# A change to a kernel

A Trainium2 kernel in raw Bass. Each change is traced through the code before it is run; then its result is given, and at the end why.

## The inputs

From the reference program:

~~~python
D_MODEL = 1024
BATCH = 1
SEQ = 256
DEPTH = 1
HEAD_DIM = 64
NSA_HEADS = 8
NSA_GROUPS = 2
NSA_REP = NSA_HEADS // NSA_GROUPS
CMP_BLOCK = 32
CMP_STRIDE = 16
CMP_HIDDEN = 256
SEL_BLOCK = 64
SEL_TOPK = 16
NSA_WINDOW = 512
NSA_QBLOCK = 128
SWA_HEADS = 8
SWA_KV_HEADS = 2
SWA_REP = SWA_HEADS // SWA_KV_HEADS
SWA_WINDOW = 128
SWA_QBLOCK = 128
D_FF = 4 * D_MODEL
NUM_BUCKETS = 32
MAX_DISTANCE = 1024
N_BIAS_HEADS = NSA_HEADS + SWA_HEADS
RMS_EPS = 1e-6
NSA_Q_DIM = NSA_HEADS * HEAD_DIM
NSA_KV_DIM = NSA_GROUPS * HEAD_DIM
SWA_Q_DIM = SWA_HEADS * HEAD_DIM
SWA_KV_DIM = SWA_KV_HEADS * HEAD_DIM
IN_SIZES = (NSA_Q_DIM,) + (NSA_KV_DIM,) * 6 + (3 * NSA_HEADS, SWA_Q_DIM, SWA_KV_DIM, SWA_KV_DIM, D_MODEL, D_MODEL)
IN_DIM = int(sum(IN_SIZES))
IN_OFFSETS = tuple(int(o) for o in np.cumsum(IN_SIZES)[:-1])
EPS = 1e-6
POOL_WINDOWS = (2, 4, 8, 16)
POOL_GROUPS = 4
POOL_WIDTH = D_MODEL // 2
POOL_GROUP_DIM = POOL_WIDTH // POOL_GROUPS
DN_HEADS = 8
CONV_WIDTH = 4
def setup_inputs(seed=0):
    out = dict(first_inputs(seed))
    for name, value in second_inputs(seed + 1).items():
        if name != "x":
            out[name + "_2"] = value
    return out
def setup_inputs(seed=0):
    import zlib
    import numpy as np
    out = dict(_drawn_inputs(seed))
    spreads = {}
    factors = {'attn_sinks': 6.288, 'dn_norm_w_2': 4.043, 'ffn_norm_w_2': 2.957}
    for name, (base, spread) in spreads.items():
        noise = np.random.default_rng([zlib.crc32(name.encode()), seed]).standard_normal(out[name].shape)
        drawn = base * np.exp(spread * noise) if base else spread * noise
        out[name] = jnp.asarray(drawn.astype(out[name].dtype))
    for name, factor in factors.items():
        out[name] = (out[name] * factor).astype(out[name].dtype)
    return out
~~~

## The kernel

This version passes the check below. Parts that the changes do not touch are left out, as marked.

~~~python
import concourse.bass as bass
from concourse import mybir
from contextlib import ExitStack
T = 256
D = 1024
UNITS = 457
class Sem:
    def __init__(self, handle):
        self.handle = handle
        self.value = 0
    def add(self, n):
        self.value += n
        return (self, self.value)
class Lane:
    def __init__(self, sem):
        self.sem = sem
        self.queue = []
        self.passed = {}
    def wait(self, *after):
        for a in after:
# ... lines 21 to 26 left out
            if self.passed.get(id(sem), 0) < value:
                self.passed[id(sem)] = value
                self.queue.append(lambda e, s=sem, v=value: e.wait_ge(s.handle, v))
    def do(self, fn, after=(), signal=True):
# ... lines 31 to 43 left out
class Vec(Lane):
    def tt(self, out, in0, in1, op, *after):
        return self.do(lambda e: e.tensor_tensor(out, in0, in1, op), after)
    def ts(self, out, in0, s1, s2, op0, op1, *after):
        if s2 is None:
            return self.do(lambda e: e.tensor_scalar(out, in0, s1, None, op0), after)
        return self.do(lambda e: e.tensor_scalar(out, in0, s1, s2, op0, op1), after)
    def stt(self, out, in0, s, in1, op0, op1, *after):
        return self.do(lambda e: e.scalar_tensor_tensor(out, in0, s, in1, op0, op1), after)
# ... lines 53 to 58 left out
    def reduce(self, out, in_, op, *after):
        return self.do(lambda e: e.tensor_reduce(out, in_, mybir.AxisListType.X, op), after)
class Act(Lane):
    def act(self, out, in_, func, *after, **kw):
        return self.do(lambda e: e.activation(out, in_, func, **kw), after)
class Pe(Lane):
    def mm(self, out, lhsT, rhs, start, stop, *after, signal=False):
        return self.do(lambda e: e.matmul(out, lhsT, rhs, start=start, stop=stop, skip_group_check=True),
                       after, signal)
    def tr(self, out, in_, ident, *after, signal=False):
        return self.do(lambda e: e.transpose(out, in_, ident), after, signal)
def program(nc, I, out, tap=None):
# ... lines 71 to 75 left out
    RR, RW = 4, 3
    LS = RW - 1
    LD = LS + RR
    ctx = ExitStack()
    with ctx:
        sb = lambda name, shape, dt: ctx.enter_context(nc.sbuf_tensor(name, shape, dt))
        sem = lambda name: Sem(ctx.enter_context(nc.semaphore(name)))
# ... lines 83 to 86 left out
        XH = sb("xh", [128, 8, T], F32R)
        XL = sb("xl", [128, 8, T], F32R)
# ... lines 89 to 91 left out
        WH = sb("wh", [128, RW, 1024], F32R)
        WL = sb("wl", [128, RW, 1024], F32R)
        ident = sb("ident", [128, 128], F32)
        ones = sb("ones", [128, 128], F32)
        misc = sb("misc", [128, 1412], F32)
        ET = misc[:, 0:512].rearrange("p (n t) -> p n t", n=2)
# ... lines 98 to 103 stand in the diff
        banks = [ctx.enter_context(nc.psum_tensor(f"bank{i}", [128, 512], F32)) for i in range(8)]
        idle = [[] for _ in range(8)]
        class Arena:
            def __init__(self, at, end):
                self.at, self.end = at, end
            def take(self, n, m=None):
                a = big[:, self.at:self.at + n]
                self.at += n
                assert self.at <= self.end, (self.at, self.end)
                return a if m is None else a.rearrange("p (a b) -> p a b", b=m)
        def take_bank(i):
            free = idle[i]
            assert free is not None, f"bank {i} is in use"
            idle[i] = None
            return banks[i], free
        def quad(x):
            return x[:, :].rearrange("p (a b) -> p a b", b=128)
        def flat(x):
            return x.rearrange("p a b -> p (a b)")
# ... lines 123 to 125 left out
        ones_ready = dve.memset(ones[:, :], 1.0)
        act.act(misc[:, 0:1], ones[:, 0:1], AF.Copy, ones_ready)
        COL = {}
        n = 0
        for name, w in (("mix_pre", 8), ("mix_post", 8), ("mlp_pre", 8), ("mlp_post", 8), ("mix2", 8), ("ffn", 8),
                        ("pool_scale", 4), ("conv", 96), ("dn", 1), ("eps", 1), ("mhalf", 1), ("bd", 8)):
            COL[name] = cols[:, n:n + w]
            n += w
        EPS = COL["eps"]
        MHALF = COL["mhalf"]
        EPS_ = 1e-6
        BD = COL["bd"]
# ... lines 138 to 143 stand in the diff
            def fetch(self, upto):
                while self.got < min(upto, UNITS) and (self.got < RR or self.got - RR in self.lo):
                    v = self.got
                    self.load[v] = []
                    for w in self.cuts(v):
                        s = self.load_sem[v % RR] if w.stop == 1024 else self.early[v]
                        self.load[v].append(sp.dma(raw[:, v % RR, w], I["wst"][v][:, w], s, self.lo.get(v - RR)))
                    self.got += 1
            def split(self, upto):
                while self.cut < min(upto, UNITS) and (self.cut < RW or self.cut - RW in self.done):
                    v = self.cut
                    w_free = self.done.get(v - RW)
                    self.hi[v], self.lo[v] = [], []
                    for n, w in enumerate(self.cuts(v)):
                        x, h = raw[:, v % RR, w], WH[:, v % RW, w]
                        self.hi[v].append(act.act(h, x, AF.Copy, self.load[v][n], w_free))
                        self.lo[v].append(dve.tt(WL[:, v % RW, w], x, h.bitcast(F32), ALU.subtract, self.load[v][n],
                                                 self.hi[v][n], w_free))
                    self.cut += 1
            def cuts(self, v):
                return [slice(0, 512), slice(512, 1024)] if v < 2 else [slice(0, 1024)]
            def take(self):
# ... lines 166 to 172 stand in the diff
                return v, WH[:, v % RW, :], WL[:, v % RW, :], self.hi[v], self.lo[v]
        st = Stream()
        sides = []
        soon = []
        pending = []
# ... lines 178 to 193 left out
        def unit(parts, evac, hooks=None, at=0):
            n = 0
            if at == 0:
                run_soon()
                flush()
            for _ in parts:
# ... lines 200 to 202 left out
                if n == at:
# ... lines 204 to 210 left out
            pending.append(evac)
# ... lines 212 to 215 left out
        def main_bank():
            which, at = mains
# ... lines 218 to 222 left out
        def gs(k):
# ... lines 224 to 226 left out
        def products(outs, free, x, ready, nk=8, k0=0, first=True, last=True, end=None):
            v, wh, wl, h_ok, l_ok = st.take()
# ... lines 229 to 242 left out
        def two_products(oa, ob, free, x, ready, end):
            two = [(o, st.take()) for o in (oa, ob)]
            for k in range(8):
                xh, xl = x(k)
                c = slice(k * 128, k * 128 + 128)
                for o, (v, wh, wl, h_ok, l_ok) in two:
                    if v < 2:
                        h_ok, l_ok = h_ok[k // 4], l_ok[k // 4]
                    pe.mm(o, wh[:, c], xh, k == 0, False, free, h_ok, high(ready[k]))
                    pe.mm(o, wh[:, c], xl, False, False, ready[k])
                    t = pe.mm(o, wl[:, c], xh, False, k == 7, l_ok, signal=k == 7)
                    if t:
                        st.done[v] = t
# ... lines 256 to 258 left out
        def tile(evac, x, ready, **kw):
            i = main_bank()
            b, free = take_bank(i)
            end = {}
            def ev():
                idle[i] = [evac(b[:, 0:T], end["t"])]
            unit(products([b[:, 0:T]], free, x, ready, end=end), ev, **kw)
        def tiles(evacs, x, ready, pair=True, stat=None, name=None):
            kw = {}
            if stat:
                def spread():
                    tok[name] = stat.into(RSB)
                kw = {"hooks": {1: stat.sums, 4: spread}, "at": 4}
            if pair:
# ... lines 273 to 275 left out
                def ev():
                    idle[ia] = [evacs[0](ba[:, 0:T], end[0])]
                    idle[ib] = [evacs[1](bb[:, 0:T], end[1])]
                unit(two_products(ba[:, 0:T], bb[:, 0:T], fa + fb, x, ready, end), ev)
            for e in evacs[2 if pair else 0:]:
                tile(e, x, ready, **kw)
                kw = {}
        def split_into(h, l, src, *after):
            a = act.act(h, src, AF.Copy, *after)
            b = dve.tt(l, src, h.bitcast(F32), ALU.subtract, a, *after)
# ... lines 286 to 319 stand in the diff
                for tile in range(2):
                    t = pe.mm(b[:, T + 128 * tile:T + 128 * tile + 128],
                              RS2[:, 2 + tile:3 + tile].broadcast_to([128, 128]), ident[:, :], True, True, self.t,
                              tok["ident"], signal=True)
                return b[:, T:2 * T], t
            def into(self, dst, *after):
                rs, t = self.spread()
                a = act.act(dst, rs, AF.Copy, t, *after)
                idle[self.bank] = [a]
                return a
        tok = {}
        A = Arena(0, 32768)
        H = A.take(2048, T)
        RSA, RSB, RTMP, ACC = A.take(T), A.take(T), A.take(T), A.take(T)
        SQ4 = big[:, A.at - T:A.at + 3 * T].rearrange("p (a b) -> p a b", b=T)
        SQ = A.take(SQN * T, T)
        TMP = A.take(1024, T)
        BASE = A.at
        def unscaled(c, gain, ok, *free):
            g = gain[:, c:c + 1]
            h = act.act(XH[:, c, :], H[:, c, :], AF.Copy, ok, c_ready, *free, scale=g)
            l = dve.stt(XL[:, c, :], H[:, c, :], g, XH[:, c, :].bitcast(F32), ALU.mult, ALU.subtract, h, *free)
            return [h, l]
        def scaled_side(gain, rs_name, name, free, last=None):
# ... lines 344 to 348 left out
            for c in range(9):
                while c == 8 and last and not tok.get(last):
                    yield
                if c < 8:
                    m[c] = dve.stt(TMP[:, c % 2, :], H[:, c, :], gain[:, c:c + 1], RSB, ALU.mult, ALU.mult,
                                   tok[rs_name], got.get(c - 2))
                if c:
                    got[c - 1] = split_into(GH[:, c - 1, :], GL[:, c - 1, :], TMP[:, (c - 1) % 2, :], m[c - 1], *free, tok.get(last))
# ... lines 357 to 365 left out
        QN_QS = A.take(2048, T)
        QN, QS = QN_QS[:, 0:4, :], QN_QS[:, 4:8, :]
# ... lines 368 to 370 left out
        SA, SB = A.take(2048, T), A.take(2048, T)
# ... lines 372 to 411 left out
        HRS = Z[:, 328:330]
# ... lines 413 to 416 left out
        stat = Stat(7, 8, ring=[SQ[:, i, :] for i in range(3)] + [TMP[:, i, :] for i in range(4)])
        X = {}
# ... lines 419 to 431 left out
        def bias_side():
            VB = flat(QS)[0:16, 0:384]
# ... lines 434 to 438 left out
            scr = nc.dram_tensor("toeplitz", [16, 16, 384], F32).ap()
            t = sp.dma(scr, VB[:, None, :].broadcast_to([16, 16, 384]), s_w, t)
            tok["vb"] = t
            for a in range(8):
                yield
                src = bass.AP(scr.tensor, 127 - 16 * a, [[383, 16], [6144, 16], [1, 256]])
# ... lines 445 to 471 left out
        def compress_side():
# ... lines 473 to 499 left out
            for i in range(4):
                t = pe.tr(b[:, 32 * i:32 * i + 30], HTM[:, 128 * i:128 * i + 128], ident[0:30, 0:30], t, tok["ident"],
                          signal=i == 3)
# ... lines 503 to 520 left out
        def compressed_side():
# ... lines 522 to 524 left out
            for tile in range(2):
                ts = slice(128 * tile, 128 * tile + 128)
                x = SC[:, tile, :, 0:15]
                m = CM[:, tile:tile + 1, :]
                for g in range(2):
                    bank, free = take_bank(6 + g)
# ... lines 531 to 549 left out
                sc_ok[tile] = dve.tt(ST[:, tile, 3, :], ST[:, tile, 2, :], GS[:, tile, 0:8], ALU.mult, s, tok["gs"])
# ... lines 551 to 558 left out
            for tile in range(2):
                b = banks[6 + tile]
                t = pe.mm(b[:, :], PCT[tile], BDV.rearrange("p a b -> p (a b)"), True, True, done[tile], tok["bdv"],
                          signal=True)
# ... lines 563 to 618 left out
        def a_values(s):
# ... lines 620 to 625 left out
            for m, h in enumerate(heads):
                for j in range(nb):
                    t = pe.mm(banks[i][:, 64 * h:64 * h + 64], PTS[s % NP_][:, (m * nb + j) * 128:(m * nb + j) * 128 + 128],
                              V[:, j, v:v + 64], j == 0, j == nb - 1, free, pts[s], tok["v"],
                              signal=m == 1 and j == nb - 1)
# ... lines 631 to 644 left out
                e = dve.tt(r, r, GS[:, tile, 8 + 8 * kind:16 + 8 * kind], ALU.mult, e, tok["gs"])
# ... lines 646 to 658 left out
        def to_features(src, chunk0, tile, ok, i):
# ... lines 660 to 664 left out
            ts = slice(128 * tile, 128 * tile + 128)
# ... lines 666 to 704 left out
        for u in range(4):
            def parts(u=u):
                v, wh, wl, h_ok, l_ok = st.take()
# ... lines 708 to 716 left out
            def ev(u=u):
# ... lines 718 to 720 left out
                for tile, (b, i) in enumerate(((b0, i0), (b1, i1))):
                    r += [act.act(V[:, tile, :], b[:, 0:384], AF.Copy, tok["tm"], stat.t, scale=RS2[:, 2 + tile:3 + tile]),
                          act.act(GT[:, tile, :], b[:, 384:408], AF.Tanh, tok["tm"], half_rs,
                                  scale=HRS[:, tile:tile + 1])]
# ... lines 725 to 755 left out
        Y = QN_QS
        YA, YB_ = flat(TMP[:, 0:2, :]), flat(TMP[:, 2:4, :])
        y_ok = {}
        hold = {}
        def up_pair(i):
# ... lines 761 to 763 left out
            for n, (gate, chunk0, name) in enumerate(((SA, 0, "ga"), (SB, 4, "gb"))):
                b, free = bs[n]
                def ev(n=n, gate=gate, name=name, b=b):
                    g = flat(gate[:, 2 * i:2 * i + 2, :])
                    a = dve.stt((YA, YB_)[n], g, 1.0, b[:, :], ALU.add, ALU.mult, ends[n]["t"],
                                [tok[name + str(c)] for c in (2 * i, 2 * i + 1)], hold.get("y"))
                    idle[ids[n]] = [a]
# ... lines 771 to 773 left out
                    src = flat(SA[:, 2 * i:2 * i + 2, :])
                    s = dve.tt(src, YA, YB_, ALU.add, a, hold["a"])
                    hold["y"] = s
                    def parts_of_y():
                        h = act.act(flat(XH[:, 2 * i:2 * i + 2, :]), src, AF.Copy, s, tok["x_read"], scale=0.5)
                        l = dve.stt(flat(XL[:, 2 * i:2 * i + 2, :]), src, 0.5,
                                    flat(XH[:, 2 * i:2 * i + 2, :]).bitcast(F32), ALU.mult, ALU.subtract, h,
# ... lines 781 to 783 left out
                unit(products([b[:, 0:T], b[:, T:2 * T]], free, gs, up_in, nk=4, k0=chunk0, end=ends[n]), ev)
        for i in range(4):
            up_pair(i)
        g_free = st.done[st.v]
        flush()
        run_soon()
        if tap:
            tap("Y", XH[:, :, :].bitcast(F32), list(y_ok.values()))
        stat = Stat(7, 8)
        def ev_y(c):
            def f(ps, t):
# ... lines 795 to 804 stand in the diff
            for c in range(9):
                if c < 8:
                    m[c] = dve.stt(y[:, c, :], y[:, c, :], gain[:, c:c + 1], rs, ALU.mult, ALU.mult, t)
                    a[c] = (pool if c else dve).tt(H[:, c, :], H[:, c, :], y[:, c, :], ALU.add, m[c])
                if c:
                    got[c - 1] = unscaled(c - 1, gain_next, a[c - 1], x_free)
            idle[old.bank] = [m[7]]
            def squares():
                for c in range(8):
                    stat.add(H[:, c, :], a[c])
                    yield
                tok["squares"] = True
            if soon_:
                list(squares())
            else:
                sides.append(squares())
            return got, list(a.values())
        tiles([ev_y(c) for c in range(8)], xs, y_ok)
        flush()
        X, h_ok = turn(Y, COL["mix_post"], COL["mlp_pre"], st.done[st.v], soon_=False)
        if tap:
            tap("H1", H, h_ok)
        A = Arena(BASE, 32768)
# ... lines 828 to 830 left out
        GA, GB = A.take(2048, T), A.take(2048, T)
# ... lines 832 to 834 left out
        LT = A.take(2048, 128)
        TT_AT = A.at
        TT = A.take(2048, 128)
        VB = A.take(2048, 128)
        KD = A.take(1024, 128)
        CT = [A.take(T) for _ in range(3)]
        SM = Arena(A.at, 32768)
        TRI, SUF, NEGM = SM.take(128), SM.take(128), SM.take(128)
# ... lines 843 to 849 stand in the diff
        R16 = SM.take(64).rearrange("p (g k c) -> p g k c", g=4, k=2)
        T0 = flat(KB).rearrange("p (a b) -> p a b", b=128)
        VN = flat(VF).rearrange("p (a b) -> p a b", b=128)
        BAT = CT[2][0:16, :]
        s_l2 = sem("l2")
# ... lines 855 to 858 left out
        HT = [TMP[:, i, :] for i in range(3)]
        ht_free = [None] * 3
        def ev_hidden(n):
            def f(ps, t):
                ht = HT[n % 3]
                e = act.act(ht, ps, AF.Relu, t, ht_free[n % 3], hold.get("y"))
# ... lines 865 to 868 left out
        def rest(n, ht, r):
            free = [hid_free.get(n - 8), g_free]
            a = act.act(GH[:, n % 8, :], ht, AF.Copy, r, *free)
            b = dve.tt(GL[:, n % 8, :], ht, GH[:, n % 8, :].bitcast(F32), ALU.subtract, a, *free)
            ht_free[n % 3] = b
            hid_ok[n % 8] = [a, b]
# ... lines 875 to 888 stand in the diff
                    if q == 7:
                        evac_f(i)
                unit(products([b[:, 0:T], b[:, T:2 * T]], free, gs, hid_ok, nk=4, k0=4 * (q % 2), first=q == 0,
                              last=q == 7, end=f_end[i]), ev)
        tiles([ev_hidden(n) for n in range(4)], xs, X)
        for i in range(4):
            tile(ev_hidden(4 + i), xs, X)
        settle("squares")
        def rs2_side():
            stat.sums()
# ... lines 899 to 904 stand in the diff
                tiles([ev_hidden(4 * q + i) for i in range(4)], xs, X, pair=False)
            if q == 7:
                x_free = st.done[st.v]
# ... lines 908 to 919 stand in the diff
        side_at = [0]
        def side_bank():
            n = 3 + side_at[0] % 4
            side_at[0] += 1
            b, free = take_bank(n)
            return n, b, free
        def quads(lhs, rhs, *after, tr=False):
            n, b, free = side_bank()
            for j in range(4):
                if tr:
                    t = pe.tr(quad(b)[:, j, :], lhs(j), ident[:, :], free, *after, signal=j == 3)
                else:
                    t = pe.mm(quad(b)[:, j, :], lhs(j), rhs(j), True, True, free, *after, signal=j == 3)
            return n, b, t
        def ev_xa(c):
            def f(ps, t):
                tok[f"xa{c}"] = dve.tt(XA[:, c, :], ps, RSB, ALU.mult, t, tok["rs3"])
                return tok[f"xa{c}"]
# ... lines 938 to 940 left out
        sides.append(scaled_side(COL["mix2"], "rs3", "xs3", [g_read2], last="ba"))
        baw = []
        later(2, lambda: baw.extend(split_into(BAWH, BAWL, BAW, l2_ok, g_read2)))
        tiles([ev_xa(c) for c in range(4)], xs, X, stat=stat, name="rs3")
        b7, f7 = take_bank(7)
        def beta_parts():
            for k in range(8):
                w = slice(16 * k, 16 * k + 16)
                pe.mm(b7[0:16, 0:T], BAWH[:, w], XH[:, k, :], k == 0, False, f7, X[k], baw)
                pe.mm(b7[0:16, 0:T], BAWH[:, w], XL[:, k, :], False, False)
                tok["ba"] = pe.mm(b7[0:16, 0:T], BAWL[:, w], XH[:, k, :], False, k == 7, signal=k == 7)
# ... lines 952 to 955 left out
        def gates_side():
# ... lines 957 to 959 left out
            for tile in range(2):
                t = pe.tr(b7[:, T + 16 * tile:T + 16 * tile + 16], BAT[:, 128 * tile:128 * tile + 128],
                          ident[0:16, 0:16], t, signal=True)
# ... lines 963 to 1033 left out
        order = [8 + h for h in range(8)] + [u for h in range(8) for u in (h, 16 + h, 24 + h)]
# ... lines 1035 to 1037 left out
        def at(n, fn):
            agenda.setdefault(n, []).append(fn)
# ... lines 1040 to 1045 left out
        def step(n, mm, evac, lag=1):
            got = {}
            def first():
                got["x"] = mm()
            def second():
                k, b, t = got["x"]
                idle[k] = evac(b, t)
            at(n, first)
            at(n + lag, second)
# ... lines 1055 to 1071 left out
        def key_scales(n):
            hs = slice(4 * n, 4 * n + 4)
# ... lines 1074 to 1082 left out
        def query_scales(n):
            hs = slice(4 * n, 4 * n + 4)
            r = R16[:, 2 + n, 1, :].rearrange("p (t h) -> p t h", t=2)
            tok[f"rq{n}"] = dve.ts(RQ[:, :, hs], r, 128 ** -0.5, None, ALU.mult, None, tok[f"r{2 + n}"])
# ... lines 1087 to 1104 left out
        def kq_evac(i, b, t):
            d = DC[:, 4 * i:4 * i + 4, :]
            tok[f"at{i}"] = dve.tt(d, quad(b), d, ALU.mult, t, tok[f"lt{i}"])
            return [tok[f"at{i}"]]
# ... lines 1109 to 1113 left out
        def v_evac(i, b, t):
            beta = B2[:, :, 2 * i:2 * i + 2].rearrange("p t h -> p h t")[:, :, :, None].broadcast_to([128, 2, 2, 128])
            tok[f"vb{i}"] = dve.tt(VB[:, 4 * i:4 * i + 4, :].rearrange("p (h t) e -> p h t e", t=2),
# ... lines 1117 to 1126 left out
        for i in range(2):
            n = 21 + 16 * i
            step(n, lambda i=i: four_sums(i), lambda b, t, i=i: four_norms(i, b, t), lag=2)
            at(n + 6, lambda i=i: key_scales(i))
            for k in (2 * i, 2 * i + 1):
                step(n + 8 + k % 2, lambda i=k: kb_mm(i), lambda b, t, i=k: kb_evac(i, b, t))
                step(n + 12 + k % 2, lambda i=k: kk_mm(i), lambda b, t, i=k: kk_evac(i, b, t))
            step(n + 10, lambda i=i: kd_mm(i), lambda b, t, i=i: kd_evac(i, b, t))
        n += 15
# ... lines 1136 to 1142 stand in the diff
        s_d1, s_d2, s_d3, s_d4 = (sem(f"diag{i}") for i in range(4))
        scr1 = nc.dram_tensor("diag_in", [16, 8, 16, 16], F32).ap()
        scr2 = nc.dram_tensor("diag_out", [2, 16, 8, 16, 16], F32).ap()
        BLF, BIF, BOF = (GB[:, i, :] for i in range(3))
        BL = BLF.rearrange("p (a b) -> p a b", b=16)
        BI = BIF.rearrange("p (a b) -> p a b", b=16)
        C2 = [TMP[:, i, :].rearrange("p (a b) -> p a b", b=16) for i in range(2)]
        def diag_out():
            lt_ok = [tok[f"lt{i}"] for i in range(4)]
            for i in range(8):
                p = slice(16 * i, 16 * i + 16)
                t = sp.dma(scr1[:, i, :, :].rearrange("a j i -> j a i"), LT[p, :, p], s_d1, lt_ok)
            tok["d1"] = t
        def substitute():
# ... lines 1157 to 1170 left out
            for k in range(2):
                tok["blocks"] = pool.dma(C2[k], scr2[k].rearrange("a b i c -> (b i) a c"), s_d4, v, list(G.values()))
        def expand(i):
            for k, dst in ((0, T0), (1, TT)):
                o = dst[:, 4 * i:4 * i + 4, :].rearrange("p a (b c) -> p a b c", c=16)
                t = dve.tt(o, C2[k][:, 4 * i:4 * i + 4, None, :].broadcast_to([128, 4, 8, 16]),
                           BD[:, None, :, None].broadcast_to([128, 4, 8, 16]), ALU.mult, tok["blocks"],
                           [tok[f"lt{x}"] for x in range(4)])
            tok[f"t{i}"] = t
        at(n, diag_out)
# ... lines 1181 to 1187 stand in the diff
                                   ALU.mult, tok.get(f"y{i}"), tok[f"lt{i}"])
        def y_mm(level, i):
            n, b, t = quads(lambda j: VB[:, 4 * i + j, :], lambda j: T0[:, 4 * i + j, :], tok[f"m{i}"], tok[f"t{i}"])
            tok[f"y{i}"] = t
            if level < 2:
                mask(level + 1, i)
            return n, b, t
        YS = flat(GB).rearrange("p (a b) -> p a b", b=128)
        def y_evac(i, b, t):
            tok[f"ye{i}"] = act.act(YS[:, 4 * i:4 * i + 4, :], quad(b), AF.Copy, t, tok.get(f"zr{i}"), tok["inverted"])
# ... lines 1198 to 1202 left out
            tok[f"zr{i}"] = t
            return n, b, t
        def z_evac(i, which, b, t):
            x = (T0, TT)[which][:, 4 * i:4 * i + 4, :]
            r = dve.tt(x, x, quad(b), ALU.subtract, t, tok[f"zr{i}"])
# ... lines 1208 to 1215 stand in the diff
            n += 4
            w = (0, 1) if level < 2 else (1,)
            for i in range(4):
                for k, which in enumerate(w):
                    step(n + len(w) * i + k, lambda i=i, which=which: z_mm(i, which),
                         lambda b, t, i=i, which=which: z_evac(i, which, b, t), lag=len(w) - k)
            n += 4 * len(w)
        hc = lambda h, tile: 2 * h + tile
        OR = LT
# ... lines 1225 to 1229 left out
        def r_v0(i):
            return quads(lambda j: TT[:, hc(4 * i + j, 0), :], lambda j: VB[:, hc(4 * i + j, 0), :], all_t(i),
# ... lines 1232 to 1235 left out
        def r_s(i):
            return quads(lambda j: KD[:, 4 * i + j, :], lambda j: VN[:, hc(4 * i + j, 0), :], tok[f"v0{i}"],
                         tok[f"kd{i}"])
        def r_se(i, b, t):
            tok[f"st{i}"] = act.act(T0[:, 4 * i:4 * i + 4, :], quad(b), AF.Copy, t, [tok[f"y{k}"] for k in range(4)],
                                    [tok[f"t{k}"] for k in range(4)])
            return [tok[f"st{i}"]]
        def r_o0(i):
            return quads(lambda j: DC[:, hc(4 * i + j, 0), :], lambda j: VN[:, hc(4 * i + j, 0), :],
                         tok[f"at{2 * i}"], tok[f"at{2 * i + 1}"])
        def r_o0e(i, b, t):
            tok[f"o0{i}"] = act.act(rows(OR, i, 0), quad(b), AF.Copy, t, tok[f"m{2 * i}"], tok[f"m{2 * i + 1}"])
            return [tok[f"o0{i}"]]
        def r_w(i):
            return quads(lambda j: K[:, 4 * i + j, 128:256], lambda j: T0[:, 4 * i + j, :], tok[f"st{i}"])
        def r_we(i, b, t):
            tmp = flat(TMP[:, 2 * i:2 * i + 2, :]).rearrange("p (a b) -> p a b", b=128)
            r = dve.tt(tmp, quad(b), BE[:, 1, 4 * i:4 * i + 4, None].broadcast_to([128, 4, 128]), ALU.mult, t,
                       tok[f"bek{i}"], tok["pooled"] if i else None)
            tok[f"vb{i}"] = dve.tt(rows(VB, i, 1), rows(VB, i, 1), tmp, ALU.subtract, r)
# ... lines 1256 to 1258 left out
        def r_qe(i, b, t):
            tok[f"o1{i}"] = dve.tt(rows(OR, i, 1), quad(b), EGC[:, 1, 4 * i:4 * i + 4, None].broadcast_to([128, 4, 128]),
                                   ALU.mult, t, tok["gc"], tok[f"m{2 * i}"], tok[f"m{2 * i + 1}"])
            return [tok[f"o1{i}"]]
        def r_v1(i):
            return quads(lambda j: TT[:, hc(4 * i + j, 1), :], lambda j: VB[:, hc(4 * i + j, 1), :], tok[f"vb{i}"],
# ... lines 1265 to 1268 left out
        def r_o1(i):
            return quads(lambda j: DC[:, hc(4 * i + j, 1), :], lambda j: VN[:, hc(4 * i + j, 1), :], tok[f"v1{i}"])
        def r_o1e(i, b, t):
            tok[f"o1{i}"] = dve.tt(rows(OR, i, 1), rows(OR, i, 1), quad(b), ALU.add, t, tok[f"o1{i}"])
            return [tok[f"o1{i}"]]
# ... lines 1274 to 1291 stand in the diff
            tok[f"os{i}"] = dve.tt(x, x, sc, ALU.mult, tok[f"on{i // 2}"])
        def o_tr(i):
            return quads(lambda j: OR[:, 4 * i + j, :], None, tok[f"os{i}"], tr=True)
        def o_evac(i, b, t):
            o = flat(VB[:, 4 * i:4 * i + 4, :])
# ... lines 1297 to 1323 stand in the diff
            for g in range(4):
                x = XA[:, g, :]
                ring = (TMP[:, 3, :], RTMP)
                prev, t = x, tok[f"xa{g}"]
                for i in range(g + 1):
                    n = 1 << i
                    dst = ring[i % 2]
                    u = [pool.copy(dst[:, 0:n], prev[:, 0:n], t, tok.get("pool_free"), G[7]),
# ... lines 1332 to 1342 left out
                t = pe.mm(b[:, 0:T], PW[:, g, :], x, True, True, free, t, l2_ok, signal=True)
                yield
                sc = COL["pool_scale"][:, g:g + 1]
                h = act.act(XH[:, g, :], b[:, 0:T], AF.Copy, t, xa_read, scale=sc)
                l = dve.stt(XL[:, g, :], b[:, 0:T], sc, XH[:, g, :].bitcast(F32), ALU.mult, ALU.subtract, h)
                idle[i] = [l]
                pool_in[g] = [h, l]
            tok["pooled"] = tok["pool_free"]
        def ev_fn(dst, name, func, **kw):
            def f(ps, t):
                tok[name] = act.act(dst, ps, func, t, **kw)
                return tok[name]
            return f
        unit(beta_parts(), lambda: None)
        mains[:] = [[0, 1, 2], 1]
        xa_read = tok["ba"]
        settle("xs3_all")
        G = tok["xs3"]
        if tap:
# ... lines 1362 to 1372 stand in the diff
            b, free = take_bank(bi)
            end = {}
            def ev(i=i, b=b, bi=bi, end=end):
                g = flat(GA[:, 2 * i:2 * i + 2, :])
                a = dve.stt(g, g, 1.0, b[:, :], ALU.add, ALU.mult, end["t"], [tok[f"ga{c}"] for c in range(8)])
                idle[bi] = [a]
                tok[f"ya{i}"] = a
            unit(products([b[:, 0:T], b[:, T:2 * T]], free, xs, pool_in, nk=4, end=end), ev)
        tok["pool_read"] = st.done[st.v]
        for c in range(8):
            tile(ev_fn(GB[:, c, :], f"gb{c}", AF.Tanh, scale=0.5), gs, G)
        g_read2 = st.done[st.v]
# ... lines 1385 to 1389 left out
        def ev_merge(c):
            def f(ps, t):
                g = GB[:, c, :]
                a = dve.stt(g, g, 1.0, ps, ALU.add, ALU.mult, t, tok[f"gb{c}"])
                s = dve.tt(g, g, GA[:, c, :], ALU.add, a, tok[f"ya{c // 2}"])
                def parts_of_merged():
                    h = act.act(GH[:, c, :], g, AF.Copy, s, g_read2, scale=0.5)
                    l = dve.stt(GL[:, c, :], g, 0.5, GH[:, c, :].bitcast(F32), ALU.mult, ALU.subtract, h, g_read2)
# ... lines 1398 to 1402 left out
        og_read = st.done[st.v]
        st.split(st.used + RW)
        flush()
        run_soon()
        if tap:
            tap("MG", GH[:, :, :].bitcast(F32), list(y_ok.values()))
            tap("PM", XH[:, :, :].bitcast(F32), list(og_ok.values()))
        h_ok = {}
        X = {}
        stat = Stat(7, 8, og_read, lane=dve)
        def ev_mix(c):
            def f(ps, t):
                h_ok[c] = dve.tt(H[:, c, :], H[:, c, :], ps, ALU.add, t)
# ... lines 1416 to 1428 left out
        A = Arena(32768 - 14848, 32768)
# ... lines 1430 to 1580 left out
        G = tok["xs4"]
# ... lines 1582 to 1584 left out
        last = {"act": None, "dve": None, "pool": None}
# ... lines 1586 to 1589 left out
        def build_side():
# ... lines 1591 to 1598 left out
            def scale(g):
                for j in range(4):
                    v = act.act(VG[j], onehot[g % 4][:, j, 1, :].bitcast(F32), AF.Copy, flats[g], vg_free[j],
                                scale=GATE[:, 4 * g + j:4 * g + j + 1])
# ... lines 1603 to 1674 left out
        used = {}
# ... lines 1676 to 1707 left out
        FS = big[:, 3072:3080]
        s_fin, s_out = sem("fin"), sem("out")
        fin_ok = sp.dma(FW, I["fnw"], s_fin, parts[63])
        for tile in range(2):
            r = []
            for half_ in range(2):
                w = slice(512 * half_, 512 * half_ + 512)
                o, _ = accs[2 * tile + half_]
                r.append(act.act(O[:, tile, w], o[:, :], AF.Square, out_ok[tile], parts[63],
                                 accum_out=FS[:, 2 * tile + half_:2 * tile + half_ + 1]))
# ... lines 1718 to 1743 left out
def prepare(inputs):
# ... lines 1745 to 1748 left out
    def feature_tiles(w):
        n = w.shape[1] // 128
        tiles.append(w.reshape(8, 128, n, 128).transpose(2, 1, 0, 3).reshape(n, 128, 1024))
# ... lines 1752 to 1756 left out
    qn, kc, vc, ks, vs, kw, vw, gn, qs, kk, vv, ga, gb = part
# ... lines 1758 to 1760 left out
    feature_tiles(np.concatenate([kc, vc, ks, kw, pairs(qn)], 1))
    tm = np.concatenate([vs, vw, vv, gates, np.zeros((1024, 104), f)], 1)
    tiles.append(tm.reshape(4, 2, 128, 512).transpose(0, 2, 1, 3).reshape(4, 128, 1024))
    feature_tiles(np.concatenate([kk, pairs(qs), ga, gb], 1))
# ... lines 1765 to 1768 left out
    feature_tiles(x["w_out"][0])
    w1, w2 = x["w_mlp_in"][0], x["w_mlp_out"][0]
    for q in range(9):
        if q < 8:
            feature_tiles(w1[:, 512 * q:512 * q + 512])
        if q > 0:
            tiles.append(half_tiles(w2[512 * q - 512:512 * q]))
    w = x["w_in_2"][0]
# ... lines 1777 to 1783 stand in the diff
    feature_tiles(x["peer_w_query_2"][0])
    tiles.append(x["peer_down_2"][0].reshape(128, 128, 8, 128).transpose(1, 3, 2, 0).reshape(128, 128, 1024))
    tiles.append(x["peer_up_2"][0].reshape(128, 128, 1024).transpose(1, 0, 2))
    wst = np.concatenate(tiles, 0)
    cols = [x[k].reshape(-1, 128).T for k in ("norm_mix_pre", "norm_mix_post", "norm_mlp_pre", "norm_mlp_post",
# ... lines 1789 to 1806 left out
    cmask = np.concatenate([np.where(ok, 0, -1e30), ok], 2).astype(f)
# ... lines 1808 to 1853 left out
~~~

## The check

Each version is built for the chip and then run in the instruction-level simulator with its race detector on. The run must end, and the outputs must be finite and agree with the reference within bounds. A version can fail by a data race, a semaphore race, a deadlock, NaN or inf, wrong values, a read of memory that it has not written, or a refusal by the build. The simulator fills memory that was never written with NaN and refuses most reads of bytes that still belong to an earlier tile.

## Change 1, to the kernel above

~~~diff
--- before.py
+++ after.py
@@ -98,6 +98,7 @@
         GATE = misc[:, 512:768]
         IOTA = misc[:, 768:896]
         RS2 = misc[:, 896:900]
+        RS4 = misc[:, 900:902]
         VG = [misc[:, 900:1028], misc[:, 1028:1156], ones[:, :], ident[:, :]]
         TG = misc[:, 1156:1412]
         cols = sb("cols", [128, I["cols"].shape[1]], F32)
@@ -138,6 +139,7 @@
         class Stream:
             def __init__(self):
                 self.used = self.cut = self.got = 0
+                self.ahead = LS
                 self.early = [sem("early0"), sem("early1")]
                 self.load_sem = [sem(f"load{i}") for i in range(RR)]
                 self.load, self.hi, self.lo, self.done = {}, {}, {}, {}
@@ -166,7 +168,7 @@
                 v = self.used
                 self.used += 1
                 self.fetch(v + LD + 1)
-                self.split(v + LS + 1)
+                self.split(v + self.ahead + 1)
                 self.fetch(v + LD + 1)
                 assert v < self.cut
                 self.v = v
@@ -286,34 +288,43 @@
             return [a, b]
         SQN = 3
         class Stat:
-            def __init__(self, bank, n, *free, lane=None, ring=None):
+            def __init__(self, bank, n, *free, lane=None, ring=None, alone=1):
+                self.alone, self.own = alone, []
                 self.ring = ring or [SQ[:, i, :] for i in range(SQN)]
                 self.bank, self.n, self.free, self.c = bank, n, list(free), 0
                 self.lane = lane or pool
                 self.read = {}
-            def add(self, src, *after):
+            def add(self, src, *after, by=None):
                 c = self.c
                 self.c += 1
                 r = self.ring
                 s = r[c % len(r)]
-                a = act.act(s, src, AF.Square, self.read.get(c - len(r)), self.free, *after)
+                after = (self.read.get(c - len(r)), self.free, *after)
+                a = by.tt(s, src, src, ALU.mult, *after) if by else act.act(s, src, AF.Square, *after)
                 if c == 0:
                     self.prev = a
                 elif c == 1:
                     self.sum = self.read[0] = self.read[1] = self.lane.tt(ACC, r[0], s, ALU.add, self.prev, a, self.free)
-                elif c < self.n - 1:
+                elif c < self.n - self.alone:
                     self.sum = self.read[c] = self.lane.tt(ACC, ACC, s, ALU.add, self.sum, a)
-                self.last, self.at = a, s
+                else:
+                    self.own.append((s, a))
                 return a
-            def sums(self):
+            def sums(self, scale=None):
                 b, free = take_bank(self.bank)
                 for tile in range(2):
                     ts = slice(128 * tile, 128 * tile + 128)
                     o = b[:, tile:tile + 1]
                     pe.mm(o, ACC[:, ts], ones[:, 0:1], True, False, free, self.sum, ones_ready)
-                    t = pe.mm(o, self.at[:, ts], ones[:, 0:1], False, True, self.last, signal=True)
+                    for n, (s, a) in enumerate(self.own):
+                        t = pe.mm(o, s[:, ts], ones[:, 0:1], False, n == len(self.own) - 1, a,
+                                  signal=n == len(self.own) - 1)
                 self.used = t
-                t = dve.ts(RS2[:, 0:2], b[:, 0:2], 1.0 / D, EPS_, ALU.mult, ALU.add, t)
+                if scale is None:
+                    t = dve.ts(RS2[:, 0:2], b[:, 0:2], 1.0 / D, EPS_, ALU.mult, ALU.add, t)
+                else:
+                    t = [dve.ts(RS2[:, n:n + 1], b[:, n:n + 1], scale[:, n:n + 1], EPS_, ALU.mult, ALU.add, t)
+                         for n in range(2)]
                 self.t = pool.tt(RS2[:, 2:4], RS2[:, 0:2], MHALF.broadcast_to([128, 2]), ALU.pow, t, c_ready)
             def spread(self):
                 b = banks[self.bank]
@@ -795,10 +806,12 @@
                 stat.add(ps, t)
                 return act.act(Y[:, c, :], ps, AF.Copy, t)
             return f
-        def turn(y, gain, gain_next, x_free, soon_=True):
+        def turn(y, gain, gain_next, x_free, soon_=True, scale=None):
             nonlocal stat
+            st.ahead = LS
+            st.split(st.used + LS)
+            stat.sums(scale)
             st.split(st.used + RW)
-            stat.sums()
             rs, t = stat.spread()
             old, stat = stat, Stat(6, 8, stat.used, lane=dve)
             m, a, got = {}, {}, {}
@@ -843,7 +856,6 @@
         LM = SM.take(384, 128)
         BAW, BAWH, BAWL = SM.take(128), GH[:, 7, 0:128], GL[:, 7, 0:128]
         PW = SM.take(512, 128)
-        JUNK = SM.take(128)
         ALOG, DTB = SM.take(8), SM.take(8)
         B2, G2, E2, U2, W2, NGC, EGC, ESF, RQ, RK, BRK, SS, BE = (SM.take(16, 8) for _ in range(13))
         INV = SM.take(68, 17)
@@ -875,14 +887,15 @@
         f_end = [{} for _ in range(4)]
         f_stat = []
         def evac_f(i):
-            r = [dve.tt(Y[:, 2 * i + c, :], banks[3 + i][:, T * c:T * c + T], RSA, ALU.mult, f_end[i]["t"], tok["rs2"])
-                 for c in range(2)]
-            idle[3 + i] = r
-            for c in range(2):
-                f_stat[0].add(Y[:, 2 * i + c, :], r[c])
+            b = banks[3 + i]
+            idle[3 + i] = [f_stat[0].add(b[:, T * c:T * c + T], f_end[i]["t"], by=dve if i == 3 and c else None)
+                           for c in range(2)]
+            idle[3 + i].append(dve.tt(Y[:, 2 * i:2 * i + 2, :], b[:, :].rearrange("p (a b) -> p a b", b=T),
+                                      RSA[:, None, :].broadcast_to([128, 2, T]), ALU.mult, f_end[i]["t"], tok["rs2"]))
         def mlp_out(q):
             for i in range(4):
                 b, free = take_bank(3 + i) if q == 0 else (banks[3 + i], None)
+                st.ahead = LS - 1 if (q, i) == (7, 3) else LS
                 def ev(q=q, i=i):
                     for k in range(4):
                         hid_free[4 * q + k] = f_end[i]["t"]
@@ -899,6 +912,9 @@
             yield
             yield
             tok["rs2"] = dve.tt(RSA, RSB, RSB, ALU.mult, stat.into(RSB))
+            r = dve.tt(RS4, RS2[:, 2:4], RS2[:, 2:4], ALU.mult, stat.t)
+            r = dve.tt(RS4, RS4, RS4, ALU.mult, r)
+            tok["rs2_4"] = dve.ts(RS4, RS4, 1.0 / D, None, ALU.mult, None, r)
         sides.append(rs2_side())
         for q in range(1, 8):
             if q > 1:
@@ -908,12 +924,13 @@
             mlp_out(q - 1)
         flush()
         run_soon()
-        f_stat.append(Stat(7, 8, stat.used, ht_free, ring=[SQ[:, i, :] for i in range(3)] + [TMP[:, i, :] for i in range(4)]))
+        f_stat.append(Stat(7, 8, stat.used, ht_free, ring=[SQ[:, i, :] for i in range(3)] + [TMP[:, i, :] for i in range(4)],
+                           alone=2))
         stat = f_stat[0]
         mlp_out(7)
         g_free = st.done[st.v]
         flush()
-        X, h_ok = turn(Y, COL["mlp_post"], COL["mix2"], x_free)
+        X, h_ok = turn(Y, COL["mlp_post"], COL["mix2"], x_free, scale=RS4)
         if tap:
             tap("H2", H, h_ok)
         g_read2 = g_free
@@ -1136,7 +1153,6 @@
         for i in range(2):
             q3 = 4 * seq_all[4 * i + 3] + 8
             step(q3 + 1, lambda i=i: four_sums(2 + i), lambda b, t, i=i: four_norms(2 + i, b, t), lag=2)
-            at(q3 + 8, lambda i=i: query_scales(i))
         for i in range(4):
             q = 4 * seq_all[2 * i + 1] + 8
             step(q + 2, lambda i=i: kq_mm(i), lambda b, t, i=i: kq_evac(i, b, t))
@@ -1181,7 +1197,7 @@
         for i in range(4):
             at(n + 1, lambda i=i: mask(0, i))
         at(n + 1, substitute)
-        n += 25
+        n += 47
         def mask(level, i):
             s4 = slice(4 * i, 4 * i + 4)
             tok[f"m{i}"] = pool.tt(VB[:, s4, :], LT[:, s4, :], LM[:, level:level + 1, :].broadcast_to([128, 4, 128]),
@@ -1208,8 +1224,8 @@
             tok[f"t{i}"] = r
             return [r]
         for i in range(4):
-            at(n + i, lambda i=i: expand(i))
-        n += 2
+            at(n + 2 * i, lambda i=i: expand(i))
+        n += 5
         for level in range(3):
             for i in range(4):
                 step(n + i, lambda i=i, level=level: y_mm(level, i), lambda b, t, i=i: y_evac(i, b, t))
@@ -1274,18 +1290,22 @@
         def squares(i, tile):
             for j in range(4):
                 h = 4 * i + j
-                t = act.act(JUNK, OR[:, hc(h, tile), :], AF.Square, tok[f"o{tile}{i}"], tok.get("junk"),
-                            accum_out=SS[:, tile, h:h + 1])
-                tok["junk"] = t
+                junk = CT[j // 2][:, 128 * (j % 2):128 * (j % 2) + 128]
+                t = act.act(junk, OR[:, hc(h, tile), :], AF.Square, tok[f"o{tile}{i}"], tok.get(f"ct{j // 2}"),
+                            tok.get("junk"), accum_out=SS[:, tile, h:h + 1])
+            tok["junk"] = t
             tok[f"ss{i}"] = t
         def out_norms(i):
+            query_scales(i)
             hs = slice(4 * i, 4 * i + 4)
             s, rq = SS[:, :, hs], RQ[:, :, hs]
             r = dve.tt(s, s, rq, ALU.mult, tok[f"ss{i}"], tok[f"rq{i}"])
             r = dve.tt(s, s, rq, ALU.mult, r)
             r = dve.ts(s, s, 1.0 / 128, EPS_, ALU.mult, ALU.add, r)
-            r = pool.tt(s, s, MHALF[:, :, None].broadcast_to([128, 2, 4]), ALU.pow, r)
-            tok[f"on{i}"] = dve.tt(s, s, rq, ALU.mult, r)
+            tok[f"on{i}"] = pool.tt(s, s, MHALF[:, :, None].broadcast_to([128, 2, 4]), ALU.pow, r)
+        def out_scales(i):
+            hs = slice(4 * i, 4 * i + 4)
+            tok[f"on{i}"] = dve.tt(SS[:, :, hs], SS[:, :, hs], RQ[:, :, hs], ALU.mult, tok[f"on{i}"])
         def o_scale(i):
             x = OR[:, 4 * i:4 * i + 4, :].rearrange("p (h t) e -> p h t e", t=2)
             sc = SS[:, :, 2 * i:2 * i + 2].rearrange("p t h -> p h t")[:, :, :, None].broadcast_to([128, 2, 2, 128])
@@ -1297,27 +1317,31 @@
             k = slice(2 * i, 2 * i + 2)
             m = dve.stt(o, b[:, :], COL["dn"], flat(SZ[:, k, :]), ALU.mult, ALU.mult, t,
                         [tok[f"z{c}"] for c in (2 * i, 2 * i + 1)], tok[f"v1{i // 2}"])
-            r = split_into(flat(XH[:, k, :]), flat(XL[:, k, :]), o, m, tok["pool_read"])
+            tok[f"og{i}"] = m
+            return [m]
+        def o_parts(i):
+            k = slice(2 * i, 2 * i + 2)
+            r = split_into(flat(XH[:, k, :]), flat(XL[:, k, :]), flat(VB[:, 4 * i:4 * i + 4, :]), tok[f"og{i}"],
+                           tok["pool_read"])
             for c in (2 * i, 2 * i + 1):
                 og_ok[c] = r
-            return [m]
         for i in range(4):
             v = 4 * seq_all[16 + 2 * i + 1] + 9
             step(max(n + 1 + i, v), lambda i=i: v_mm(i), lambda b, t, i=i: v_evac(i, b, t))
         for i in range(2):
-            m = (n + 4, 4 * len(order) + 10)[i]
+            m = (n + 4, max(n + 6, 4 * len(order) + 4))[i]
             for k, (mm, evac) in enumerate(((r_v0, r_v0e), (r_s, r_se), (r_o0, r_o0e), (r_w, r_we), (r_q, r_qe),
                                             (r_v1, r_v1e), (r_o1, r_o1e))):
-                step(m + (3 - i) * k, lambda i=i, mm=mm: mm(i), lambda b, t, i=i, evac=evac: evac(i, b, t))
-            at(m + (3 - i) * 3, lambda i=i: squares(i, 0))
-            m += (3 - i) * 6
-            at(m + 2, lambda i=i: squares(i, 1))
-            at(m + 5, lambda i=i: out_norms(i))
-            m -= 12
-            m = max(m, 4 * len(order) + 17 - 21)
+                step(m + 3 * k, lambda i=i, mm=mm: mm(i), lambda b, t, i=i, evac=evac: evac(i, b, t))
+            at(m + 9, lambda i=i: squares(i, 0))
+            at(m + 20, lambda i=i: squares(i, 1))
+            at(m + 23, lambda i=i: out_norms(i))
+            at(m + 27, lambda i=i: out_scales(i))
+            m = max(m + (28, 34)[i], 4 * len(order) + 4 * 7 + 1)
             for k in (2 * i, 2 * i + 1):
-                at(m + 21 + 2 * (k % 2), lambda i=k: o_scale(i))
-                step(m + 23 + 2 * (k % 2), lambda i=k: o_tr(i), lambda b, t, i=k: o_evac(i, b, t))
+                at(m + 2 * (k % 2), lambda i=k: o_scale(i))
+                step(m + 3 + 4 * (k % 2), lambda i=k: o_tr(i), lambda b, t, i=k: o_evac(i, b, t))
+                at(m + 5 + 4 * (k % 2), lambda i=k: o_parts(i))
         pool_in = {}
         s_inv = sem("inv")
         def pool_side():
@@ -1362,11 +1386,13 @@
             tap("XN", GH[:, :, :].bitcast(F32), list(G.values()))
         sides.append(gates_side())
         sides.append(pool_side())
-        for c in range(8):
+        for c in range(4):
             tile(ev_fn(GA[:, c, :], f"ga{c}", AF.Tanh, scale=0.5), gs, G)
         sides.append(delta_side())
         for u in order:
             tile(ev_conv(u) if u < 24 else ev_fn(SZ[:, u - 24, :], f"z{u - 24}", AF.Silu), gs, G)
+        for c in range(4, 8):
+            tile(ev_fn(GA[:, c, :], f"ga{c}", AF.Tanh, scale=0.5), gs, G)
         settle("pooled")
         for i in range(4):
             bi = main_bank()
@@ -1777,7 +1803,7 @@
     xa, qkv, z, ba, ga, gb = np.split(w, [512, 3584, 4608, 4624, 5648], axis=1)
     q, k, v = np.split(qkv, 3, axis=1)
     qvz = np.stack([q, v, z], 1).reshape(1024, 3, 8, 128).transpose(0, 2, 1, 3).reshape(1024, 3072)
-    feature_tiles(np.concatenate([xa, ga, k, qvz], 1))
+    feature_tiles(np.concatenate([xa, ga[:, 0:512], k, qvz, ga[:, 512:1024]], 1))
     tiles.append(half_tiles(x["w_pool_up_2"][0]))
     feature_tiles(np.concatenate([gb, x["w_dn_up_2"][0]], 1))
     feature_tiles(x["w_mix_out_2"][0])
~~~

### Trace

1. Hunks in order.
 - RS4 = misc[:, 900:902], inside VG[0].
 - Stream gains ahead = LS = 2, and take() splits to v + ahead + 1.
 - Stat gains alone and own; add() gains by; sums() gains scale.
 - turn() splits to used + LS, calls sums(scale), then splits to used + RW.
 - JUNK goes.
 - evac_f squares raw PSUM of banks 3 to 6 and scales two chunks in one VectorE op.
 - mlp_out lowers ahead for (7,3).
 - rs2_side writes RS4; f_stat gets alone=2; the second turn passes RS4.
 - query_scales moves into out_norms; agenda offsets 25 to 47 and 2 to 5; expand every 2 slots.
 - squares writes into CT; out_scales and o_parts are split off; the recurrence schedule changes.
 - ga chunks 4 to 7 move after `order`, in kernel and weights.

2. RS4: are the bytes free and written before use? misc[900:902] is disjoint from RS2 (896:900), and VG[0] belongs to the later PEER part (scale(g)). The writes are RS2[:, 2:4] squared, squared again, then times 1/D, chained by r. The final token rs2_4 is waited on nowhere printed. The reader is `dve.ts(RS2[:, n:n+1], b[:, n:n+1], scale[:, n:n+1], EPS_, ..., t)`, where t is the last sums matmul. That matmul waits for a, the square of chunk 7, which `by=dve` put on VectorE after rs2_4. VectorE is FIFO, so its later count implies the RS4 writes. Ordered through PE.

3. Arithmetic: Y = ps * RSA with RSA = rs², so mean Y² = sum(ps²) * rs⁴ / D. RS4 holds exactly that factor, one column per token tile, matching column n of the sums bank. The algebra is right.

4. Stat counts. With n = 8 and alone = 1: c=0 sets prev, c=1 starts ACC, c=2..6 add, c=7 goes to own. The old code used c < 7, so this is identical. With alone = 2: c=2..5 add, and c=6 and c=7 go to own. sums gives start on ACC, n=0 without stop, n=1 with stop and signal, per tile. Ring length is 7: c=7 reuses slot 0, waiting on read[0], the first ACC add. c=6 holds slot 6 untouched. No ring overwrite.

5. Stream. For (7,3) at v, ahead is 1, so split(v+2) leaves unit v+1 cut and v < cut holds. turn() restores 2 and calls split(used+2). Its condition `cut - RW in done` uses units finished before the flush. The final split(used+RW) is as before. No cycle appears.

6. evac_f operands. For i=3, c=1 the call becomes `by.tt(s, src, src, ALU.mult)` with src = banks[6][:, 256:512]. Both tensor inputs are PSUM. The Trainium skill's PSUM page says VectorE may take at most one tensor input from PSUM; a second is read as zeros with no error reported. That would zero the chunk-7 square, about one eighth of the sum, shifting the norm by roughly 7 percent where chunk energies are alike. Whether the builder refuses this or the simulator models the zero is not shown. This is a broken rule, with an uncertain detector.

7. evac_f ordering. For i=0, f_end[0]["t"] releases two ScalarE squares reading banks[3][:, 0:256] and [:, 256:512]. The next line is `dve.tt(Y[:, 0:2, :], b[:, :]..., RSA..., f_end[i]["t"], tok["rs2"])`, reading all 512 columns of bank 3 on VectorE. Does anything order the two engines? The VectorE op waits on f_end and rs2 only, and rs2 was made long before. The ScalarE squares wait on f_end, ring reads and free. Neither holds the other's token. The old code had a single engine on this bank: VectorE read PSUM into Y, and the squares read Y in SBUF after r[c].

8. Is a read beside a read harmless? The PSUM page of the Trainium skill states that ScalarE-read with VectorE-read on one bank and quadrant raises PSUM_COLLISION, disjoint columns included, and returns wrong data. Middle trip i=2 has the same shape on bank 5. At i=3, ScalarE squares columns 0:256 of bank 6 while VectorE squares 256:512 and then reads all 512. All four banks are exposed, whenever the engines arrive together after the last matmul. Ring waits might separate some trips, but slots 0 to 3 have no earlier reader, so i=0 and i=1 have no such delay. Contrast pool_side, where the VectorE read of b waits on h from ScalarE, and ev_y, where both reads are on ScalarE.

9. Bank release: idle[3+i] holds both squares and the VectorE read, three tokens, so a later writer waits for all. Y is read in turn() by dve.stt after the VectorE write, with rs's t behind the sums. Chunks 6 and 7 in Y are written after the chunk-7 square whose token PE awaited. Their reader is on the same queue, and its t comes through PE and `pool.tt` from the `dve.ts` on RS2 in sums, which VectorE issues after the Y write, so its count covers that write.

10. squares into CT: the halves of CT[0] and CT[1] are 128 wide and fit T = 256. The waits are tok ct0 or ct1 and the previous junk. Agenda: n is near 52 at diag_out; +47, +5 and 12+12+8 give about 136. squares(0,0) falls near 149, beyond 4*32 = 128, so the conv evacuations issue earlier. The writers of ct tokens are left out. BAT is CT[2] and is untouched.

11. query_scales now runs right before its consumer and returns tok rq{i}, awaited by out_norms. It needs r{2+i}, made at q3+1 plus lag 2, far earlier. out_scales at m+27 follows out_norms at m+23. o_scale is at least m+28, or m+34 for i=1. o_tr is 3 later, o_evac one after that, and o_parts at +5 finds og{i}. For k odd: o_tr at +7, evac +8, o_parts +9. Each token precedes its use.

12. Weights: ga[:, 0:512] before k, and ga[:, 512:1024] after qvz and before pool_up. This matches tiles for c in 0..3, then order, then 4..7. Counts stay at 8, so UNITS = 457 holds. ga{c} tokens are all set before the ya evacuations flush. Whether the earlier delta_side outruns gates_side rests on omitted lines.

13. Weighing: two faults sit in evac_f. The double PSUM input is certain in the code but its reporter is unclear. The unordered ScalarE and VectorE reads of one bank occur on all four banks, and a conflict check meets them at bank 3, before the chunk-7 square. The forecast is a PSUM bank conflict; a pass remains possible if shared reads are tolerated and the two-input form is computed plainly.

Verdict before the run: it fails with a data race (chance of passing: 36 in 100).

### Result

The version was refused by the build.

~~~text
AssertionError: tensor_tensor: in0 and in1 cannot both be in PSUM; an instruction reads at most one non-scalar input from PSUM (copy one to SBUF first)
  line 1769, in _: dve.emit(e)
  line 43, in emit: fn(engine)
  line 35, in <lambda>: self.queue.append(lambda e: fn(e).then_inc(self.sem.handle, 1))
  line 46, in <lambda>: return self.do(lambda e: e.tensor_tensor(out, in0, in1, op), after)
~~~

## Trying a fix

Step 6 found it: `by=dve` for `i == 3`, `c == 1` makes `src` both `in0` and `in1`, in `bank6`; line 46 is `Vec.tt`. A repair that keeps this `tensor_tensor` on VectorE must give it one SBUF input. The unordered reads of steps 7 and 8 are mended too.

~~~diff
--- before.py
+++ after.py
@@ -301,5 +301,9 @@
                 s = r[c % len(r)]
                 after = (self.read.get(c - len(r)), self.free, *after)
-                a = by.tt(s, src, src, ALU.mult, *after) if by else act.act(s, src, AF.Square, *after)
+                if by:
+                    a = by.ts(s, src, 1.0, None, ALU.mult, None, *after)
+                    a = by.tt(s, s, src, ALU.mult, a)
+                else:
+                    a = act.act(s, src, AF.Square, *after)
                 if c == 0:
                     self.prev = a
@@ -889,8 +893,9 @@
         def evac_f(i):
             b = banks[3 + i]
-            idle[3 + i] = [f_stat[0].add(b[:, T * c:T * c + T], f_end[i]["t"], by=dve if i == 3 and c else None)
-                           for c in range(2)]
-            idle[3 + i].append(dve.tt(Y[:, 2 * i:2 * i + 2, :], b[:, :].rearrange("p (a b) -> p a b", b=T),
-                                      RSA[:, None, :].broadcast_to([128, 2, T]), ALU.mult, f_end[i]["t"], tok["rs2"]))
+            first = f_stat[0].add(b[:, 0:T], f_end[i]["t"])
+            second = f_stat[0].add(b[:, T:2 * T], f_end[i]["t"], first, by=dve if i == 3 else None)
+            y = dve.tt(Y[:, 2 * i:2 * i + 2, :], b[:, :].rearrange("p (a b) -> p a b", b=T),
+                       RSA[:, None, :].broadcast_to([128, 2, T]), ALU.mult, f_end[i]["t"], tok["rs2"], first, second)
+            idle[3 + i] = [first, second, y]
         def mlp_out(q):
             for i in range(4):
~~~

VectorE now copies chunk 7 into its ring slot and multiplies that SBUF copy by the PSUM source, one PSUM input each time. The square's token still follows the `RS4` writes. Each bank's readers run one after another, and the squares wait only on earlier PE, ring and hidden-tile work, so no cycle appears. What remains is a fault the refusal hid, most likely in the shifted agenda, where `CT` writers and several recurrence lines are left out. Chance of passing: 77 in 100.

The patched version passed the check.

The pass confirms that the refusal is gone and shows no other fault in the checked program; the patched version was not run on a chip. The patch cures the fault. It gives up the overlap of the last two squares and of each bank's readers, and VectorE gains a copy. The forecast's "the squares wait only on earlier PE, ring and hidden-tile work" is false: `second` also waits on `first`. The ordering hunk was not tested alone.

## Why change 1 failed

The rule is that a VectorE instruction takes at most one tensor input from PSUM; the PSUM page of the Trainium skill states it. One slice named twice still fills both inputs, so sharing bytes is no exemption. Before the change `Stat.add` made every square with `act.act(s, src, AF.Square, ...)`, which has a single tensor input, and `evac_f` squared `Y` in SBUF. The `dve.tt` that fills `Y` was legal throughout, since `RSA` lies in SBUF.

On a chip. The build refuses this version, so no program exists and nothing reaches a chip.

The trace in hindsight. Step 6 found the exact operand pair and the page's rule, then left the builder's reaction open. Step 13 ranked the bank conflict first because bank 3 comes "before the chunk-7 square", but the build emits every instruction before any is simulated. The certain illegal operand should have led the forecast, as a refusal by the build.

Steps 7 and 8 name a second hazard: squares on ScalarE and the scaling read on VectorE share a bank with nothing between them. No run tested it, since the build stopped first and the patched version orders these reads through `first` and `second`.

Step 8 also stops its ring count short. What it says of slots 0 to 3 is true, but with seven slots, c = 0 to 6 each take a slot with no earlier reader in this `Stat`, and only c = 7 waits for `read[0]`. So i = 2 has no ring delay either.

To carry over. When a change moves a square or product to a VectorE instruction with two tensor inputs, such as `tensor_tensor`, check where both inputs live: one PSUM slice given twice counts as two PSUM inputs. Rank an operand that breaks a stated rule on every schedule ahead of a conflict that could only appear once the program runs.
